# A change to a kernel

A Trainium2 kernel in raw Bass. Each change is traced through the code before it is run; then its result is given, and at the end why.

## The inputs

From the reference program:

~~~python
D_MODEL = 1024
BATCH = 1
SEQ = 512
DEPTH = 1
HEAD_DIM = 64
ROPE_DIM = HEAD_DIM // 4
ROPE_THETA = 500000.0
NORM_EPS = 1e-6
D_FF = 2816
NSA_HEADS = 8
NSA_KV_GROUPS = 2
NSA_HPG = NSA_HEADS // NSA_KV_GROUPS
CMP_BLOCK = 32
CMP_STRIDE = 16
CMP_HIDDEN = 2 * HEAD_DIM
SLC_BLOCK = 64
SLC_TOPN = 16
WIN = 512
Q_BLOCK = 128
FORCE = 1e9
DIL_PAIRS = ((128, 1), (512, 4), (2048, 16))
DIL_GROUPS = len(DIL_PAIRS)
DIL_HEADS = 4
DIL_BLOCK = 128
NSA_Q = NSA_HEADS * HEAD_DIM
NSA_KV = NSA_KV_GROUPS * HEAD_DIM
DIL_W = DIL_HEADS * HEAD_DIM
IN_SIZES = (NSA_Q, 6 * NSA_KV, 3 * NSA_HEADS, 3 * DIL_GROUPS * DIL_W, 2 * D_MODEL)
N_IN = sum(IN_SIZES)
NEG = -1e30
kernel_name = "hybrid_nsa_dilated_macaron_block"
_drawn_inputs = setup_inputs
def setup_inputs(seed: int = 0) -> dict:
    key = jax.random.key(seed)
    ks = jax.random.split(key, 20)
    f32 = jnp.float32
    def w(k, shape, fan_in):
        return jax.random.normal(k, shape, f32) * fan_in ** -0.5
    def gain(k, shape):
        return 1.0 + 0.02 * jax.random.normal(k, shape, f32)
    x = jax.random.normal(ks[0], (BATCH, SEQ, D_MODEL), f32)
    offset = jax.random.randint(ks[1], (BATCH, 1), 0, 4096, dtype=jnp.int32)
    positions = (offset + jnp.arange(SEQ, dtype=jnp.int32)[None, :]).astype(jnp.int32)
    return {
        "x": x,
        "positions": positions,
        "norm_ffn1": gain(ks[2], (DEPTH, D_MODEL)),
        "ffn1_w_in": w(ks[3], (DEPTH, D_MODEL, 2 * D_FF), D_MODEL),
        "ffn1_w_out": w(ks[4], (DEPTH, D_FF, D_MODEL), D_FF),
        "norm_mix": gain(ks[5], (DEPTH, D_MODEL)),
        "w_in": w(ks[6], (DEPTH, D_MODEL, N_IN), D_MODEL),
        "cmp_pos": 0.02 * jax.random.normal(ks[7], (DEPTH, 2, CMP_BLOCK, HEAD_DIM), f32),
        "cmp_w1": w(ks[8], (DEPTH, 2, CMP_BLOCK * HEAD_DIM, CMP_HIDDEN), CMP_BLOCK * HEAD_DIM),
        "cmp_w2": w(ks[9], (DEPTH, 2, CMP_HIDDEN, HEAD_DIM), CMP_HIDDEN),
        "w_branch_nsa": w(ks[10], (DEPTH, NSA_Q, D_MODEL), NSA_Q),
        "w_branch_dil": w(ks[11], (DEPTH, DIL_W, D_MODEL), DIL_W),
        "w_out": w(ks[12], (DEPTH, D_MODEL, D_MODEL), D_MODEL),
        "norm_ffn2": gain(ks[13], (DEPTH, D_MODEL)),
        "ffn2_w_in": w(ks[14], (DEPTH, D_MODEL, 2 * D_FF), D_MODEL),
        "ffn2_w_out": w(ks[15], (DEPTH, D_FF, D_MODEL), D_FF),
        "norm_final": gain(ks[16], (D_MODEL,)),
    }
def setup_inputs(seed=0):
    import zlib
    import numpy as np
    out = dict(_drawn_inputs(seed))
    spreads = {}
    factors = {'norm_ffn1': 6.455,
     'norm_mix': 8.0,
     'cmp_pos': 37.616,
     'norm_ffn2': 18.692,
     'norm_final': 8.163}
    for name, (base, spread) in spreads.items():
        noise = np.random.default_rng([zlib.crc32(name.encode()), seed]).standard_normal(out[name].shape)
        drawn = base * np.exp(spread * noise) if base else spread * noise
        out[name] = __import__('jax').numpy.asarray(drawn.astype(out[name].dtype))
    for name, factor in factors.items():
        out[name] = (out[name] * factor).astype(out[name].dtype)
    return out
~~~

## The kernel

This version passes the check below. Parts that the changes do not touch are left out, as marked.

~~~python
from contextlib import ExitStack
import numpy as np
import concourse.bass as bass
from concourse import mybir
ALU = mybir.AluOpType
ACT = mybir.ActivationFunctionType
AX = mybir.AxisListType
F32 = mybir.dt.float32
F32R = mybir.dt.float32r
BF16 = mybir.dt.bfloat16
I32 = mybir.dt.int32
P = 128
T = 512
D = 1024
FF = 2816
TT = T // P
KD = D // P
# ... lines 18 to 29 left out
EPS = 1e-6
# ... lines 31 to 45 left out
VCOL = 2 * P + NG
# ... lines 47 to 60 left out
    for at in (BANDCOL - NEAR, FARCOL):
# ... lines 62 to 71 left out
def build(nc, x, positions, norm_ffn1, ffn1_w_in, ffn1_w_out, norm_mix, w_in, cmp_pos, cmp_w1, cmp_w2,
# ... lines 73 to 75 left out
    with outer:
        def sem(name):
            return outer.enter_context(nc.semaphore(name))
        edge = [16512]
        def at(name, shape, offset, dt=F32):
            return nc.alloc_sbuf_tensor_at(name, shape, dt, offset=offset)
# ... lines 82 to 91 left out
        x_sums = small("x_sums", [P, 2, TT])
# ... lines 93 to 95 left out
        ROW = 18944
        RAW = ROW + 7 * 2048
# ... lines 98 to 100 left out
        def block_at(i, part=0):
            return MAIN + i * BLOCK + part * 4096
# ... lines 103 to 106 left out
        tmp_b = at("tmp_b", [P, T], ROW + 4 * 2048)
        square = at("square", [P, 2, T], ROW + 5 * 2048)
# ... lines 109 to 111 left out
        w_hi = at("w_hi", [P, 2, KD * VCOL], RAW + 2 * KD * VCOL * 4, F32R)
        w_lo = at("w_lo", [P, 2, KD * VCOL], RAW + 2 * 2 * KD * VCOL * 4, F32R)
        xT = at("xT", [P, KD, T], block_at(0))
        xg_hi = at("xg_hi", [P, KD, T], block_at(2), F32R)
        xg_lo = at("xg_lo", [P, KD, T], block_at(4), F32R)
        xs = at("xs", [P, KD, T], block_at(10))
        x_nat = at("x_nat", [P, TT, D], block_at(8))
# ... lines 119 to 126 stand in the diff
        raws = [w_raw[:, 0, 0:SLOT], w_raw[:, 1, 0:SLOT]]
        raws += [at(f"raw_{r}", [P, SLOT], block_at(12 + r))[:, :] for r in (2, 3, 4)]
        squared = at("squared", [P, KD, T], block_at(0))
        y = at("y", [P, 6, T], block_at(6))
        edge[0] = block_at(6) + 6 * T * 4
# ... lines 132 to 152 left out
        gains = vec_cols[:, 0:32].rearrange("p (n m) -> p n m", n=4)
        pos_t = vec_cols[:, 32:64].rearrange("p (v j) -> p v j", v=2)
        ident = const[:, 0:P]
        ones = const[:, P:2 * P]
# ... lines 157 to 162 left out
        ps = outer.enter_context(nc.psum_tensor("ps", [P, 8, T], F32))
# ... lines 164 to 191 left out
        U_GM, U_BR = {}, {}
# ... lines 193 to 197 left out
        for mm in range(KD // 2):
# ... lines 199 to 205 left out
        U_WO = []
        for mm in range(KD // 2):
# ... lines 208 to 211 left out
        BASE = (1, N_UNITS)
# ... lines 213 to 216 left out
        UNITS = 6
# ... lines 218 to 248 left out
        H1_BANKS, H2_BANKS = (0, 1, 4, 5), (2, 3, 6, 7)
# ... lines 250 to 272 left out
        x_squared = sem("x_after_ffn1_squared")
        pos_landed = sem("positions_landed")
        small_landed = sem("mixer_constants_landed")
# ... lines 276 to 283 stand in the diff
        var_ready = sem("variance_ready")
        std_ready = sem("std_ready")
        diag_ready = sem("rstd_diagonal_ready")
# ... lines 287 to 298 left out
        up_sems = {n: sem(f"up_{n}") for n in per_ffn}
        def up(i, name, value):
            return up_sems[name], value + i * per_ffn[name]
# ... lines 302 to 366 left out
        CH = [("t", U_CTOK, 0, "tok0"), ("t", U_CTOK, 1, "tok1"), ("t", U_K, 0, "ks"), ("t", U_K, 1, "kw")]
# ... lines 368 to 424 left out
        def filled(n):
            c, part = FILL.get(n, (0, (0, 0)))
# ... lines 427 to 493 left out
        def op_landed(eng, i, g, half):
# ... lines 495 to 500 left out
            elif kind == "D":
# ... lines 502 to 505 left out
                eng.wait_ge(raw_landed[r], value + i * RAW_COUNT[r])
            else:
                eng.wait_ge(*up(i, {1: "diff", 3: "t2_ready", 4: "t1_ready", 6: "t4_ready"}[o], n))
# ... lines 509 to 526 stand in the diff
                (at, k, c), src = piece[0], piece[1]
                p0 = piece[2] if len(piece) > 2 else 0
                rows = src.shape[0]
# ... lines 530 to 539 left out
        def load_x(eng, part, m0, m1, n):
            xv = x[0].rearrange("(t p) d -> p t d", p=P)
            for tt in range(0, TT, n):
                eng.dma_start(x_nat[:, tt:tt + n, m0 * P:m1 * P], xv[:, tt:tt + n, m0 * P:m1 * P]).then_inc(x_landed[part], 16)
# ... lines 544 to 562 left out
        def sync_up(sp, i, wi, wd):
            for kind, n, g in SEGMENTS[2:]:
# ... lines 565 to 586 left out
                else:
# ... lines 588 to 590 left out
                    sp.wait_ge(*up(i, "op_lo", 2 * (gd + 2)))
                    load_up(sp, i, n, B11, wi)
                    sp.wait_ge(*up(i, "op_lo", 2 * (gd + 3)))
# ... lines 594 to 601 stand in the diff
        def _(sp):
            load_first(sp, 0, ffn1_w_in)
            load_x(sp, 0, 0, 1, TT)
# ... lines 605 to 671 left out
        def pool_values_by_class(pl, c):
            _, _, tt, name = CH[c]
# ... lines 674 to 679 left out
        def _(pl):
# ... lines 681 to 698 left out
            pl.wait_ge(rope_done, len(ROPED))
            pl.dma_start(gain_row[:, :, :].rearrange("p a c -> p (a c)"),
                         norm_final.rearrange("(a d) -> a d", a=1).broadcast_to([P, D])).then_inc(gain_row_landed, 16)
        def act_split(act, j):
            s = j % 2
            if j >= N_UNITS:
                return
            act.wait_ge(landed[s], landed_at[j])
            if j >= 2:
                done, value = release(before_in_slot(j))
                act.wait_ge(done, value)
            else:
                act.wait_ge(*up(0, "down", 16 * 2 + 4 * (2 + j) + 4))
            w = width_of(j)
            nc.scalar.activation(w_hi[:, s, 0:w], w_raw[:, s, 0:w], ACT.Copy).then_inc(hi_ready, 1)
        def act_first_hi(act, m):
            act.wait_ge(xt_psum, m + 1)
            nc.scalar.activation(xg_hi[:, m, :], x_bank(m), ACT.Copy, scale=gains[:, 0, m:m + 1]).then_inc(g_hi, 1)
        def act_token_squares(act, tt):
            if tt:
                act.wait_ge(*up(0, "nat_squared", tt))
            for part, n in enumerate((1, 1, 2, TT)):
# ... lines 721 to 729 stand in the diff
            nc.scalar.activation(xs[:, m, :], xT[:, m, :], ACT.Copy,
                                 scale=gains[:, 2, m:m + 1]).then_inc(up_sems["xs_ready"], 1)
        def act_std(act, n):
            act.wait_ge(var_ready, n + 1)
            nc.scalar.activation(norm_s[:, 1, :], norm_s[:, 0, :], ACT.Sqrt).then_inc(std_ready, 1)
        def act_exp(act, n):
# ... lines 736 to 739 left out
            if it[0] == "cmp":
                nc.scalar.activation(probs[:, e, :], probs[:, e, :], ACT.Exp, scale=SCALE).then_inc(exp_ready, 1)
# ... lines 742 to 752 left out
            for i, at, w, m, total in parts:
                last = nc.scalar.activation(probs[:, e, i * T + at:i * T + at + w], ps[:, b + i, at:at + w], ACT.Exp,
                                            bias=stat[:, e, 1, m:m + 1], scale=-1.0,
                                            accum_out=stat[:, e, 2, total:total + 1])
# ... lines 757 to 806 left out
        def act_op_half(act, i, g, half):
# ... lines 808 to 810 left out
            part = op_part(g, half)
# ... lines 812 to 816 left out
        def act_chain(act, i, u, n, g):
# ... lines 818 to 824 left out
            elif u == 1:
                act.wait_ge(*up(i, "nat_squared", 8 if i else TT))
            nc.scalar.activation(lane(u, g, n), up_bank("y" if n == 1 else "x", g, u), ACT.Copy).then_inc(up_sems["chain_copied"], 1)
        def act_turned(act, i, u, half, g):
# ... lines 829 to 831 left out
            hi, _, bank = turned(u, half, g)
            nc.scalar.activation(hi, bank, ACT.Copy).then_inc(up_sems["p_hi"], 1)
        def act_silu22(act, i, u, g):
            act.wait_ge(*up(i, "c22", 2 * (u - 1) + g + 1))
            nc.scalar.activation(lane(u, g, 1), lane(u, g, 1), ACT.Silu,
                                 scale=rstd_col[:, 2 * g + 1:2 * g + 2]).then_inc(up_sems["silu22"], 1)
        def act_silu12(act, i, u, g):
            act.wait_ge(*up(i, "product", 14 * (u - 1) + 10 + g + 1))
            act.wait_ge(*up(i, "v11", 2 * (u - 1) + g + 1))
            nc.scalar.activation(lane(u, g, 0), up_bank("x", g, u), ACT.Silu,
                                 scale=rstd_col[:, 2 * g:2 * g + 1]).then_inc(up_sems["silu12"], 1)
        def act_sum(act, i, o):
            act.wait_ge(*up(i, "sum_ready", (S3, S1, S2, S4).index(o) + 1))
            if o == S4:
                act.wait_ge(*up(i, "plain", 1))
            elif o == S3 and i:
                act.wait_ge(wo_psum, KD)
# ... lines 849 to 855 stand in the diff
                act_op(act, i, 1)
                act_nat(act, i, 6)
# ... lines 858 to 860 left out
                nc.scalar.activation(warm[:, :], ones[:, 0:1], ACT.Silu)
            act_sum(act, i, S3)
# ... lines 863 to 871 left out
            for tt in range(TT):
                act.wait_ge(*up(i, "plain", 2 + tt))
                nc.scalar.activation(prod_lane(0, tt % 2, tt // 2), ps[:, tt, 256:512], ACT.Silu,
                                     scale=rstd_col[:, tt:tt + 1]).then_inc(up_sems["silu_plain"], 1)
# ... lines 876 to 911 left out
        def act_down(act, i, d, g0):
# ... lines 913 to 922 left out
            if i == 0 and d == 1:
                act.wait_ge(rope_args, 1)
                nc.scalar.activation(sin_t[:, :], sin_t[:, :], ACT.Sin, scale=0.5).then_inc(rope_sines, 1)
                nc.scalar.activation(cos_t[:, :], cos_t[:, :], ACT.Sin).then_inc(rope_sines, 1)
            if ends:
                nc.scalar.activation(warm[:, :], ones[:, 0:1], ACT.Sqrt)
            act_op(act, i, g0 + 3)
            if not ends:
# ... lines 931 to 945 stand in the diff
        def act_nat(act, i, m):
            act.wait_ge(*up(i, "nat_psum", m + 1))
            nc.scalar.activation(x_nat[:, :, m * P:m * P + P], ps[:, 6 + m % 2, :].rearrange("p (t c) -> p t c", c=P),
                                 ACT.Copy).then_inc(up_sems["nat_ready"], 1)
        def act_nat_squares(act, i, half):
            act.wait_ge(*up(i, "nat_ready", 4 * half + 4))
            for tt in range(TT):
                if half or tt:
                    act.wait_ge(*up(i, "nat_squared", 4 * half + tt))
                nc.scalar.activation(square[:, 0, :], x_nat[:, tt, half * T:half * T + T], ACT.Square,
                                     accum_out=x_sums[:, half, tt:tt + 1]).then_inc(up_sems["nat_squared"], 1)
# ... lines 957 to 967 left out
        def act_final(act):
            sums, var, std = last_stats[:, 0:8], last_stats[:, 8:12], last_stats[:, 12:16]
            for n, (tt, half) in enumerate(LAST_TILES):
                act.wait_ge(*up(1, "added", 16 + n + 1))
                nc.scalar.activation(squared[:, n, :], x_nat[:, tt, half * T:half * T + T], ACT.Square,
                                     accum_out=sums[:, 4 * half + tt:4 * half + tt + 1]).then_inc(fin_squares, 1)
                if half:
                    act.wait_ge(fin_var, tt + 1)
                    nc.scalar.activation(std[:, tt:tt + 1], var[:, tt:tt + 1], ACT.Sqrt).then_inc(fin_std, 1)
                    act.wait_ge(fin_rstd, tt + 1)
                    act.wait_ge(fin_gained, tt + 1)
                    nc.scalar.activation(normed[:, tt, 0:T], x_nat[:, tt, 0:T], ACT.Copy,
                                         scale=rstd_col[:, tt:tt + 1]).then_inc(fin_act, 1)
        @block.scalar
        def _(act):
# ... lines 983 to 987 left out
            nc.scalar.activation(w_hi[:, BASE[0] % 2, 0:T], raws[4][:, 0:T], ACT.Copy).then_inc(first_hi, 1)
            act.wait_ge(gains_ready, 1)
            for m in range(KD):
                act_first_hi(act, m)
                if m == 0:
                    act.wait_ge(pair_landed[0], 32)
                    nc.scalar.activation(w_hi[:, BASE[0] % 2, T:2 * T], raws[4][:, T:2 * T], ACT.Copy).then_inc(
# ... lines 995 to 1010 stand in the diff
                        act_split(act, CH[step[1]][1] + 2)
                elif step[0] == "gates":
# ... lines 1013 to 1025 left out
            for m in range(KD):
# ... lines 1027 to 1029 left out
                nc.scalar.activation(merged[m][0][:, :], gate_args(m)[0], ACT.Copy).then_inc(m_hi, 1)
# ... lines 1031 to 1045 left out
        V = nc.vector
        def dve_split(dve, j, half=None):
            s = j % 2
            if j >= N_UNITS:
                return
            w = width_of(j)
            c = slice(0, w) if half is None else slice(half * w // 2, (half + 1) * w // 2)
            dve.wait_ge(hi_ready, j + 1)
            lo = V.tensor_tensor(w_lo[:, s, c], w_raw[:, s, c], w_hi[:, s, c].bitcast(F32), ALU.subtract)
            if half != 0:
                lo.then_inc(lo_ready, 1)
        def dve_gained_lo(dve, n, m, x):
# ... lines 1058 to 1073 stand in the diff
            dve.wait_ge(std_ready, n + 1)
            link(dve, V.reciprocal(inv, std))
            link(dve, V.tensor_tensor(t, inv, inv, ALU.mult))
            link(dve, V.tensor_tensor(t, t, var, ALU.mult))
            link(dve, V.tensor_scalar(t, t, -0.5, 1.5, ALU.mult, ALU.add))
# ... lines 1079 to 1116 left out
        def dve_chunk(dve, c):
            kind, _, i, name = CH[c]
# ... lines 1119 to 1184 left out
        def dve_factor(dve, n):
# ... lines 1186 to 1201 left out
            elif it[0] == "nsa":
                _, hh, i, qts = it
# ... lines 1204 to 1247 left out
        def dve_op_half(dve, i, g, half):
            part, sl = op_part(g, half), (BASE[i] + g) % 2
# ... lines 1250 to 1289 left out
        def dve_v21(dve, i, u, g):
# ... lines 1291 to 1293 left out
            V.tensor_tensor(lane(u, g, 2), up_bank("y", g, u), lane(u, g, 2), ALU.add).then_inc(up_sems["v21"], 1)
        def dve_prod2(dve, i, u, g):
            dve.wait_ge(*up(i, "v21", 2 * (u - 1) + g + 1))
            dve.wait_ge(*up(i, "silu22", 2 * (u - 1) + g + 1))
            V.scalar_tensor_tensor(out=lane(u, g, 1), in0=lane(u, g, 2), scalar=rstd_col[:, 2 * g + 1:2 * g + 2],
                                   in1=lane(u, g, 1), op0=ALU.mult, op1=ALU.mult).then_inc(up_sems["prod2"], 1)
        def dve_prod1(dve, i, u, g):
            dve.wait_ge(*up(i, "silu12", 2 * (u - 1) + g + 1))
            dve.wait_ge(*up(i, "v11", 2 * (u - 1) + g + 1))
            V.scalar_tensor_tensor(out=lane(u, g, 3), in0=lane(u, g, 3), scalar=rstd_col[:, 2 * g:2 * g + 1],
                                   in1=lane(u, g, 0), op0=ALU.mult, op1=ALU.mult).then_inc(up_sems["prod1"], 1)
        def dve_turned(dve, i, u, half, g):
            dve.wait_ge(*up(i, "p_hi", 4 * u + 2 * half + g + 1))
            hi, lo, bank = turned(u, half, g)
            V.tensor_tensor(lo, bank, hi.bitcast(F32), ALU.subtract).then_inc(up_sems["p_lo"], 1)
        def dve_sum(dve, i, o):
            n = (S3, S1, S2, S4).index(o)
            a11, a21, a12, a22 = (by_half(xs, k, h) for k, h in ((0, 0), (0, 1), (4, 0), (4, 1)))
            if n == 0:
                dve.wait_ge(*up(i, "xs_ready", 4))
            else:
                dve.wait_ge(*up(i, "xs_ready", KD))
                dve.wait_ge(*up(i, "sum_ready", n))
            out_, x, y_, op = {S3: (s3_raw[:, :, :, :], a21, a11, ALU.subtract), S1: (a21, a21, a22, ALU.add),
                               S2: (a11, a11, a21, ALU.subtract), S4: (a12, a12, a11, ALU.add)}[o]
# ... lines 1319 to 1325 stand in the diff
                dve_sum(dve, i, S3)
                dve_op(dve, i, 1)
            for o in (S1, S2, S4) if i else (S1, S2):
# ... lines 1329 to 1332 left out
            dve_sum_lo(dve, i, S3)
# ... lines 1334 to 1341 left out
            for tt in range(TT):
                dve.wait_ge(*up(i, "silu_plain", tt + 1))
                out_ = prod_lane(0, tt % 2, tt // 2)
                V.scalar_tensor_tensor(out=out_, in0=ps[:, tt, 0:256], scalar=rstd_col[:, tt:tt + 1], in1=out_,
                                       op0=ALU.mult, op1=ALU.mult).then_inc(up_sems["prod2" if tt % 2 else "prod1"], 1)
# ... lines 1347 to 1414 left out
        def dve_add(dve, i, d, half, tt):
            if (i, d) == (1, 2):
                dve.wait_ge(*up(i, "down", 16 * d + 8 + LAST_TILES.index((tt, half)) + 1))
            else:
# ... lines 1419 to 1426 stand in the diff
        def dve_down(dve, i, d, g0):
            u = 2 * d + 1
            ends = after("D", d) is None
# ... lines 1430 to 1444 left out
            for tt in range(TT):
                dve_add(dve, i, d, 0, tt)
            if i == 0 and d < 2:
                dve_rope_tables(dve, d)
# ... lines 1449 to 1460 stand in the diff
                dve_diff(dve, i, u + 1)
                dve_op(dve, i, g0 + 4)
                for tt in range(TT):
                    dve_add(dve, i, d, 1, tt)
        def dve_segments(dve, i):
            for kind, n, g0 in SEGMENTS:
                {"P": dve_plain, "U": dve_unit, "D": dve_down}[kind](dve, i, n, g0)
        def dve_operands(dve, i):
            for m in range(KD):
                dve.wait_ge(wo_psum, m + 1)
                V.tensor_tensor(xT[:, m, :], ps[:, wo_bank(m), :], xT[:, m, :], ALU.add).then_inc(x_new, 1)
# ... lines 1472 to 1476 left out
        def dve_final(dve):
            sums, var, std, inv, t = (last_stats[:, a:a + n] for a, n in ((0, 8), (8, 4), (12, 4), (16, 4), (20, 4)))
            dve.wait_ge(gain_row_landed, 16)
            for n, (tt, half) in enumerate(LAST_TILES):
# ... lines 1481 to 1483 left out
                if half == 0:
                    V.tensor_tensor(x_nat[:, tt, 0:T], x_nat[:, tt, 0:T], gain_row[:, 0, :], ALU.mult).then_inc(fin_gained, 1)
# ... lines 1486 to 1499 left out
        def _(dve):
            V.memset(warm[:, :], 0.0)
            V.memset(tmp_b[:, :], 0.0).then_inc(cleared, 1)
# ... lines 1503 to 1509 left out
            for m in range(KD):
                dve_gained_lo(dve, 0, m, x_bank(m))
                V.tensor_scalar(xs[:, m, :], x_bank(m), gains[:, 0, m:m + 1], None,
                                ALU.mult).then_inc(up_sems["xs_ready"], 1)
                if m == 0:
                    dve.wait_ge(up_sems["op_hi"], 1)
                    V.tensor_tensor(w_lo[:, BASE[0] % 2, T:2 * T], raws[4][:, T:2 * T],
                                    w_hi[:, BASE[0] % 2, T:2 * T].bitcast(F32), ALU.subtract).then_inc(up_sems["op_lo"], 1)
                if m in (1, 3, 7):
                    dve_op_half(dve, 0, (m // 2 + 1) // 2 if m < 7 else 1, 1 if m != 3 else 0)
                if m == 3:
                    dve_sum(dve, 0, S3)
# ... lines 1522 to 1534 stand in the diff
                    dve_chunk(dve, 1)
                    dve_split(dve, 2)
                elif step[0] == "chunk":
                    c = step[1]
                    if step[-1] != (0, KD // 2):
                        dve_chunk(dve, c)
                        if ends_unit(c) and c != C_Q + 3:
                            dve_split(dve, CH[c][1] + 2)
# ... lines 1543 to 1556 left out
            for m in range(KD):
# ... lines 1558 to 1566 left out
                V.tensor_tensor(ga, ga, gb, ALU.add).then_inc(merged_ready, 1)
# ... lines 1568 to 1583 left out
        mm = nc.tensor.matmul
        def three_pass(out, pairs, before=None, first=True, final=True):
            for i, ((ah, al), (bh, bl)) in enumerate(pairs):
                if before:
                    before(i)
                mm(out, ah, bh, start=(first and i == 0), stop=False)
                mm(out, ah, bl, start=False, stop=False)
                last = mm(out, al, bh, start=False, stop=(final and i == len(pairs) - 1))
            return last
        def wtile(s, at, c=P):
# ... lines 1594 to 1600 stand in the diff
        def part_of(hi_lo):
            return hi_lo[0][:, :], hi_lo[1][:, :]
        def moving(k):
            return xg_hi[:, k, :], xg_lo[:, k, :]
        def two_products(out, sl, before, low=None):
            for k in range(KD):
                before(k)
                (hi, lo), weights = moving(k), [wtile(sl, (i * KD + k) * P) for i in range(2)]
                for i in range(2):
                    mm(out[i], weights[i][0], hi, start=(k == 0), stop=False)
# ... lines 1611 to 1614 left out
                for i in range(2):
                    last = mm(out[i], weights[i][0], lo, start=False, stop=(k == KD - 1))
                    if k == KD - 1:
                        yield last
        def pe_first_transposes(pe, m0, m1):
            for m in range(m0, m1):
                part = m if m < 2 else 2 if m < 4 else 3
                pe.wait_ge(x_landed[part], 16 * (1, 1, 2, TT)[part])
                if m == 3:
# ... lines 1624 to 1634 stand in the diff
            pe.wait_ge(*up(i, "op_lo", 2 * g + half + 1))
        def pe_turn(pe, i, u, half):
            for g in range(2):
# ... lines 1638 to 1640 left out
                elif i:
                    pe.wait_ge(*up(i, "nat_ready", KD))
# ... lines 1643 to 1646 left out
                last.then_inc(up_sems["transposed"], 1)
        def pe_bank_free(pe, i, u, o, g):
            n, (kind, was) = u - 1, before_unit(u)
            if o == 0:
                if kind == "P":
                    pe.wait_ge(*up(i, "prod2" if g else "prod1", 1))
                elif kind == "D":
                    pe.wait_ge(*up(i, "added", 8 * was + 4 + g + 1))
                else:
                    pe.wait_ge(*up(i, "silu12", 2 * (n - 1) + g + 1))
            elif o == 1:
                if kind == "P":
                    pe.wait_ge(*((x_new, KD) if i else up(i, "xs_ready", KD)))
                elif kind == "D":
                    pe.wait_ge(*up(i, "added", 8 * was + 6 + g + 1))
# ... lines 1662 to 1672 left out
        def pe_plain(pe, i, u, g0):
# ... lines 1674 to 1676 left out
            for k in range(KD):
                sl, half = (BASE[i] + k // 4) % 2, k % 4 // 2
# ... lines 1679 to 1687 left out
                wh, wl = (w[:, sl, (k % 4) * T:(k % 4) * T + T] for w in (w_hi, w_lo))
                if k == KD - 1:
                    pe.wait_ge(g_lo, KD * norm + KD)
                    for tt in range(TT):
# ... lines 1692 to 1694 left out
                        mm(ps[:, tt, :], xg_lo[:, k, tokens], wh, start=False, stop=True).then_inc(up_sems["plain"], 1)
# ... lines 1696 to 1703 left out
                if k == 3:
                    last.then_inc(up_sems["plain"], 1)
                if i == 0 and k == KD - 2:
                    pe_other_gains(pe)
        def pe_unit(pe, i, u, g0):
            n = cols_of(u)
            for o in range(7):
                sl = (BASE[i] + g0 + o) % 2
                if u == 1 and o in SUMS:
                    pe.wait_ge(*up(i, "a_lo", SUMS.index(o) + 1))
                for g in range(2):
                    pe_bank_free(pe, i, u, o, g)
                    bank = up_bank("z" if o == 2 else "y" if o in (1, 6) else "x", g, u)
                    for k in range(4):
# ... lines 1718 to 1724 stand in the diff
                        last = mm(bank, al, wh, start=False, stop=(k == 3), skip_group_check=goes_on)
                    last.then_inc(up_sems["product"], 1)
                if u > 1 and u % 2 and o < 2:
# ... lines 1728 to 1730 left out
        def pe_down_tile(pe, i, d, g0, o, tt, bank, start, stop):
            sl, part = (BASE[i] + g0 + o) % 2, 2 * d + down_part(i, d, o)[0]
            nk = ktiles_of(part)
# ... lines 1734 to 1741 stand in the diff
            last.then_inc(up_sems["down"], 1)
        def pe_down(pe, i, d, g0):
            u = 2 * d + 1
# ... lines 1745 to 1748 left out
            for o in range(2 if ends_all else 4):
                if not ends_all and o == 1:
                    pe.wait_ge(*up(i, "p_lo", 4 * (u + 1)))
                for tt in range(TT):
                    if o == 0 and tt < 2:
                        pe.wait_ge(*up(i, "silu12", 2 * (u - 1) + tt + 1))
                    elif o == 0:
                        pe.wait_ge(*up(i, "v21", 2 * (u - 1) + tt - 1))
                    elif o == 2:
                        pe.wait_ge(*up(i, "added", 8 * d + tt + 1))
                    elif ends_all and tt < 2:
                        pe.wait_ge(*up(i, "v11", 2 * (u - 1) + tt + 1))
                    elif ends_all:
                        pe.wait_ge(*up(i, "p_lo", 4 * u + 2 + tt - 1))
                    bank = ps[:, (H2_BANKS if ends_all and o else H1_BANKS)[tt], :]
# ... lines 1764 to 1772 stand in the diff
                    pe_down_tile(pe, i, d, g0, 2 + h, tt, ps[:, (H2_BANKS if h else H1_BANKS)[tt], :], False, True)
# ... lines 1774 to 1788 stand in the diff
                pe.wait_ge(*up(i, "nat_ready", m - 1))
            for tt in range(TT):
                last = nc.tensor.transpose(ps[:, 6 + m % 2, tt * P:tt * P + P], xT[:, m, tt * P:tt * P + P], ident)
            last.then_inc(up_sems["nat_psum"], 1)
        def pe_chunk(pe, c, part=(0, KD)):
            kind, u, i, name = CH[c]
            sl = u % 2
            bank = ps[:, bank_of(c), :]
            if part[0] == 0 and c == N_PRE:
# ... lines 1798 to 1817 left out
        def pe_scores(pe, n, part=0):
# ... lines 1819 to 1838 left out
            if it[0] == "nsa":
                _, hh, i, qts = it
# ... lines 1841 to 1852 left out
            _, hp, c = it
# ... lines 1854 to 1898 left out
        def pe_values(pe, n):
# ... lines 1900 to 1908 left out
            if it[0] == "nsa":
                _, hh, i, qts = it
# ... lines 1911 to 1921 left out
            _, hp, c = it
# ... lines 1923 to 1936 left out
        def pe_fill(pe, n):
            c, part = FILL[n]
# ... lines 1939 to 1966 left out
        def pe_merge_gate(pe, m, i):
            sl = U_GM[m] % 2
# ... lines 1969 to 1972 left out
        def _(pe):
            pe.wait_ge(cleared, 1)
            for _ in range(3):
                mm(ps[:, 6, :], tmp_b[:, 0:P], tmp_b[:, :], start=True, stop=True)
            pe.wait_ge(const_landed, 16)
            pe.wait_ge(gain_landed, 16)
            nc.tensor.transpose(ps[:, 7, 0:KD], vec_rows[0:KD, :], ident[0:KD, 0:KD]).then_inc(gains_psum, 1)
            pe_first_transposes(pe, 0, 1)
            pe_segments(pe, 0)
            for step in STEPS:
                if step[0] == "first_chunks":
# ... lines 1984 to 1992 stand in the diff
                elif step[0] == "chunk":
                    c = step[1]
# ... lines 1995 to 1998 left out
                elif step[0] == "hidden":
                    pe.wait_ge(tok_ready, 1)
                    pe.wait_ge(var_ready, 2)
# ... lines 2002 to 2007 left out
                elif step[0] == "hidden_t":
                    pe.wait_ge(hid_ready, 1)
                    nc.tensor.transpose(ps[:, 7, 256:256 + P], hid[:, :], ident).then_inc(hidt_psum, 1)
# ... lines 2011 to 2055 left out
            sl = U_WO[0] % 2
# ... lines 2057 to 2063 left out
            for m in range(2, KD):
                sl = U_WO[m // 2] % 2
# ... lines 2066 to 2094 left out
~~~

## The check

Each version is built for the chip and then run in the instruction-level simulator with its race detector on. The run must end, and the outputs must be finite and agree with the reference within bounds. A version can fail by a data race, a semaphore race, a deadlock, NaN or inf, wrong values, a read of memory that it has not written, or a refusal by the build. The simulator fills memory that was never written with NaN and refuses most reads of bytes that still belong to an earlier tile.

## Change 1, to the kernel above

~~~diff
--- before.py
+++ after.py
@@ -119,8 +119,9 @@
         normed = at("normed", [P, TT, D], block_at(2))
         A11, S3, A12, S2, S1, S4, A22 = range(7)
         SUMS = (S3, S2, S1, S4)
-        sum_hi = {o: at(f"sum_hi_{o}", [P, 4, 2, P], block_at(b), F32R) for o, b in ((S3, 13), (S1, 1), (S2, 0))}
-        sum_lo = {o: at(f"sum_lo_{o}", [P, 4, 2, P], block_at(b, 1), F32R) for o, b in ((S3, 13), (S1, 1), (S2, 0))}
+        sum_at = (((S3, 13), (S1, 9), (S2, 8)), ((S3, 13), (S1, 1), (S2, 0)))
+        sum_hi = [{o: at(f"sum_hi_{i}_{o}", [P, 4, 2, P], block_at(b), F32R) for o, b in sum_at[i]} for i in range(2)]
+        sum_lo = [{o: at(f"sum_lo_{i}_{o}", [P, 4, 2, P], block_at(b, 1), F32R) for o, b in sum_at[i]} for i in range(2)]
         pu_hi = [at(f"pu_hi_{u}", [P, 4, T], block_at(b), F32R) for u, b in enumerate((10, 6))]
         pu_lo = [at(f"pu_lo_{u}", [P, 4, T], block_at(b), F32R) for u, b in enumerate((11, 7))]
         scratch = at("scratch", [P, 4, T], block_at(12))
@@ -276,8 +277,9 @@
         tokens_landed = sem("shifted_tokens_landed")
         out_landed = sem("out_landed")
         xt_psum = sem("x_transposed_in_psum")
-        turned_psum = sem("x_after_ffn1_transposed_in_psum")
-        x_feature = sem("x_after_ffn1_copied")
+        x_copied = sem("x_features_copied")
+        x_summed = sem("x_after_ffn1_squares_summed")
+        square_sums = sem("x_after_ffn1_square_sums_in_psum")
         x_new = sem("residual_ready")
         g_hi = sem("xg_hi_ready")
         g_lo = sem("xg_lo_ready")
@@ -509,18 +511,18 @@
         def op_part(g, half):
             w = op_raw(g).shape[1] // 2
             return slice(half * w, (half + 1) * w)
-        def a_part(o, k, g):
-            if o in sum_hi:
-                return sum_hi[o][:, k, g, :], sum_lo[o][:, k, g, :]
+        def a_part(i, o, k, g):
+            if o in sum_hi[i]:
+                return sum_hi[i][o][:, k, g, :], sum_lo[i][o][:, k, g, :]
             kt, tile = {A11: (k, 2 * g), A12: (4 + k, 2 * g), S4: (k, 2 * g + 1), A22: (4 + k, 2 * g + 1)}[o]
             return tuple(t[:, kt, tile * P:tile * P + P] for t in (xg_hi, xg_lo))
         def by_half(t, kt, half):
             return t[:, kt:kt + 4, :].rearrange("p k (g h t) -> p h k g t", g=2, h=2)[:, half]
-        def sum_parts(o):
+        def sum_parts(i, o):
             raw = s3_raw[:, :, :, :] if o == S3 else by_half(xs, *{S1: (0, 1), S2: (0, 0), S4: (4, 0)}[o])
             if o == S4:
                 return raw, by_half(xg_hi, 0, 1), by_half(xg_lo, 0, 1)
-            return raw, sum_hi[o][:, :, :, :], sum_lo[o][:, :, :, :]
+            return raw, sum_hi[i][o][:, :, :, :], sum_lo[i][o][:, :, :, :]
         block = outer.enter_context(nc.Block())
         def load(sp, j, s, pieces):
             for piece in pieces:
@@ -594,8 +596,6 @@
                     load_up(sp, i, n, B12, wi)
                     sp.wait_ge(*up(i, "op_lo", 2 * (gd + 4)))
                     load_up(sp, i, n, B22, wi)
-        def turned_bank(m):
-            return ps[:, (2, 3, 6, 7, 4, 5, 6, 7)[m], :]
         def x_bank(m):
             return ps[:, 4 + m % 4, :]
         @block.sync
@@ -721,9 +721,15 @@
                 act.wait_ge(x_landed[part], 16 * n)
             nc.scalar.activation(square[:, :, :].rearrange("p a c -> p (a c)"), x_nat[:, tt, :], ACT.Square,
                                  accum_out=x_sums[:, 0, tt:tt + 1]).then_inc(up_sems["nat_squared"], 1)
-        def act_turned_hi(act, m):
-            act.wait_ge(turned_psum, m + 1)
-            nc.scalar.activation(xg_hi[:, m, :], turned_bank(m), ACT.Copy, scale=gains[:, 1, m:m + 1]).then_inc(g_hi, 1)
+        def act_first_copy(act, m):
+            act.wait_ge(*up(0, "xs_ready", m + 1))
+            nc.scalar.activation(xT[:, m, :], x_bank(m), ACT.Copy).then_inc(x_copied, 1)
+        def act_mix(act, m):
+            act.wait_ge(*up(0, "added", 16 + m + 1))
+            nc.scalar.activation(xg_hi[:, m, :], xT[:, m, :], ACT.Copy, scale=gains[:, 1, m:m + 1]).then_inc(g_hi, 1)
+            if m >= 2:
+                act.wait_ge(x_summed, m - 1)
+            nc.scalar.activation(square[:, m % 2, :], xT[:, m, :], ACT.Square).then_inc(x_squared, 1)
         def act_gain(act, m):
             act.wait_ge(x_new, m + 1)
             nc.scalar.activation(xg_hi[:, m, :], xT[:, m, :], ACT.Copy, scale=gains[:, 2, m:m + 1]).then_inc(g_hi, 1)
@@ -849,7 +855,7 @@
             elif i:
                 act.wait_ge(*up(i, "nat_psum", KD))
                 act.wait_ge(g_lo, 3 * KD)
-            raw, hi, _ = sum_parts(o)
+            raw, hi, _ = sum_parts(i, o)
             nc.scalar.activation(hi, raw, ACT.Copy).then_inc(up_sems["a_hi"], 1)
         def act_plain(act, i, u, g0):
             if i:
@@ -931,15 +937,8 @@
                 act_op(act, i, g0 + 4)
             elif i == 0:
                 for m in range(4):
-                    act_turned_hi(act, m)
+                    act_mix(act, m)
                 act_split(act, 0)
-                for half in range(2):
-                    for tt in range(TT):
-                        act.wait_ge(*up(i, "added", 8 * d + 4 * half + tt + 1))
-                        if half or tt:
-                            act.wait_ge(x_squared, 4 * half + tt)
-                        nc.scalar.activation(square[:, 0, :], x_nat[:, tt, half * T:half * T + T], ACT.Square,
-                                             accum_out=x_sums[:, half, tt:tt + 1]).then_inc(x_squared, 1)
         def act_segments(act, i):
             for kind, n, g0 in SEGMENTS:
                 {"P": act_plain, "U": act_unit, "D": act_down}[kind](act, i, n, g0)
@@ -995,16 +994,21 @@
                         up_sems["op_hi"], 1)
                 if m in (1, 3, 7):
                     act_op_half(act, 0, (m // 2 + 1) // 2 if m < 7 else 1, 1 if m != 3 else 0)
+                if m in (1, 3):
+                    act_first_copy(act, m - 1)
+                    act_first_copy(act, m)
                 if m in (5, 7):
                     act_token_squares(act, m - 5)
                     act_token_squares(act, m - 4)
+            for m in range(4, KD):
+                act_first_copy(act, m)
             act_segments(act, 0)
             for step in STEPS:
                 if step[0] == "first_chunks":
+                    for m in range(4, KD):
+                        act_mix(act, m)
+                    act_split(act, 1)
                     act_std(act, 1)
-                    for m in range(4, KD):
-                        act_turned_hi(act, m)
-                    act_split(act, 1)
                     act_split(act, 2)
                 elif step[0] == "chunk":
                     if step[-1] != (0, KD // 2) and ends_unit(step[1]):
@@ -1058,16 +1062,25 @@
             dve.wait_ge(g_hi, KD * n + m + 1)
             V.scalar_tensor_tensor(out=xg_lo[:, m, :], in0=x, scalar=gains[:, n, m:m + 1], in1=xg_hi[:, m, :].bitcast(F32),
                                    op0=ALU.mult, op1=ALU.subtract).then_inc(g_lo, 1)
-        def dve_feature(dve, m):
-            V.tensor_copy(xT[:, m, :], turned_bank(m)).then_inc(x_feature, 1)
+        def dve_square_sum(dve, m):
+            dve.wait_ge(x_squared, m + 1)
+            if m:
+                dve.wait_ge(x_summed, m)
+                V.tensor_tensor(tmp_b[:, :], tmp_b[:, :], square[:, m % 2, :], ALU.add).then_inc(x_summed, 1)
+            else:
+                V.tensor_copy(tmp_b[:, :], square[:, 0, :]).then_inc(x_summed, 1)
         def dve_var(dve, n):
             var = norm_s[:, 0, :]
-            if n:
-                dve.wait_ge(*((x_squared, 8) if n == 1 else up(1, "nat_squared", 8)))
+            sums = x_sums[:, 0, :]
+            if n == 1:
+                dve.wait_ge(square_sums, 1)
+                sums = ps[:, 6, 0:P].rearrange("p (t c) -> p t c", c=32)[:, :, 0]
+            elif n:
+                dve.wait_ge(*up(1, "nat_squared", 8))
                 link(dve, V.tensor_tensor(x_sums[:, 0, :], x_sums[:, 0, :], x_sums[:, 1, :], ALU.add))
             else:
                 dve.wait_ge(*up(0, "nat_squared", TT))
-            V.tensor_scalar(var, x_sums[:, 0, :], 1.0 / D, EPS, ALU.mult, ALU.add).then_inc(var_ready, 1)
+            V.tensor_scalar(var, sums, 1.0 / D, EPS, ALU.mult, ALU.add).then_inc(var_ready, 1)
         def dve_rstd(dve, n):
             var, std, inv, t = (norm_s[:, i, :] for i in range(4))
             dve.wait_ge(var_ready, n + 1)
@@ -1319,7 +1332,7 @@
             V.tensor_tensor(out_, x, y_, op).then_inc(up_sems["sum_ready"], 1)
         def dve_sum_lo(dve, i, o):
             dve.wait_ge(*up(i, "a_hi", SUMS.index(o) + 1))
-            raw, hi, lo = sum_parts(o)
+            raw, hi, lo = sum_parts(i, o)
             V.tensor_tensor(lo, raw, hi.bitcast(F32), ALU.subtract).then_inc(up_sems["a_lo"], 1)
         def dve_plain(dve, i, u, g0):
             if i:
@@ -1419,8 +1432,13 @@
                 dve.wait_ge(*up(i, "down", 16 * d + 4 * (2 * half + 1) + tt + 1))
             if d:
                 dve.wait_ge(*up(i, "added", 8 * (d - 1) + 4 * half + tt + 1))
-            elif i:
-                dve.wait_ge(*up(i, "nat_ready", KD))
+            else:
+                dve.wait_ge(*(up(i, "nat_ready", KD) if i else (x_copied, KD)))
+            if i == 0:
+                m = 4 * half + tt
+                V.scalar_tensor_tensor(out=xT[:, m, :], in0=ps[:, H1_BANKS[tt], :], scalar=0.5, in1=xT[:, m, :],
+                                       op0=ALU.mult, op1=ALU.add).then_inc(up_sems["added"], 1)
+                return
             cols = slice(half * T, half * T + T)
             V.scalar_tensor_tensor(out=x_nat[:, tt, cols], in0=ps[:, (H2_BANKS if half and (i, d) == (1, 2) else H1_BANKS)[tt], :], scalar=0.5, in1=x_nat[:, tt, cols],
                                    op0=ALU.mult, op1=ALU.add).then_inc(up_sems["added"], 1)
@@ -1449,12 +1467,13 @@
             dve_op(dve, i, g0 + 3)
             if ends and i == 0:
                 for m in range(4):
-                    dve.wait_ge(turned_psum, m + 1)
-                    dve_gained_lo(dve, 1, m, turned_bank(m))
-                    dve_feature(dve, m)
+                    dve_gained_lo(dve, 1, m, xT[:, m, :])
+                    dve_square_sum(dve, m)
                 dve_split(dve, 0)
-                for tt in range(TT):
-                    dve_add(dve, i, d, 1, tt)
+                for m in range(4, KD):
+                    dve_add(dve, i, d, 1, m - 4)
+                    dve_gained_lo(dve, 1, m, xT[:, m, :])
+                    dve_square_sum(dve, m)
             if not ends:
                 if i == 0 and d:
                     dve_rope_tables(dve, 2)
@@ -1522,13 +1541,9 @@
             dve_segments(dve, 0)
             for step in STEPS:
                 if step[0] == "first_chunks":
+                    dve_split(dve, 1)
                     dve_var(dve, 1)
                     dve_rstd(dve, 1)
-                    for m in range(4, KD):
-                        dve_gained_lo(dve, 1, m, turned_bank(m))
-                    for m in range(4, KD):
-                        dve_feature(dve, m)
-                    dve_split(dve, 1)
                 elif step[0] == "row":
                     dve_row(dve)
                     dve_chunk(dve, 0)
@@ -1594,7 +1609,6 @@
             return w_hi[:, s, at:at + c], w_lo[:, s, at:at + c]
         def pe_row(pe):
             pe.wait_ge(diag_ready, 1)
-            pe.wait_ge(x_feature, KD)
             for tt in range(TT):
                 last = mm(ps[:, 6, tt * P:tt * P + P], ones, tmp_a[:, tt * P:tt * P + P], start=True, stop=True)
             last.then_inc(row_psum, 1)
@@ -1624,11 +1638,13 @@
                     pe.wait_ge(gains_ready, 1)
                 if m > 3:
                     pe.wait_ge(*up(0, "xs_ready", m - 3))
+                    pe.wait_ge(x_copied, m - 3)
                 for tt in range(TT):
                     last = nc.tensor.transpose(x_bank(m)[:, tt * P:tt * P + P], x_nat[:, tt, m * P:m * P + P], ident)
                 last.then_inc(xt_psum, 1)
         def pe_other_gains(pe):
             pe.wait_ge(*up(0, "xs_ready", KD))
+            pe.wait_ge(x_copied, KD)
             pe.wait_ge(vec_landed, 16 * 4)
             nc.tensor.transpose(ps[:, 7, 0:64], vec_rows[:, :], ident[0:64, 0:64]).then_inc(more_gains, 1)
         def pe_op_ready(pe, i, g, half):
@@ -1718,7 +1734,7 @@
                         if g == 0 and k % 2 == 0:
                             pe_op_ready(pe, i, g0 + o, k // 2)
                         wh, wl = (w[:, sl, k * n:k * n + n] for w in (w_hi, w_lo))
-                        ah, al = a_part(o, k, g)
+                        ah, al = a_part(i, o, k, g)
                         goes_on = o > 2
                         mm(bank, ah, wh, start=(k == 0 and not goes_on), stop=False, skip_group_check=goes_on)
                         mm(bank, ah, wl, start=False, stop=False, skip_group_check=goes_on)
@@ -1734,8 +1750,12 @@
             for k in range(nk):
                 if tt == 0 and k % (nk // 2) == 0:
                     pe_op_ready(pe, i, g0 + o, k // (nk // 2))
-                ph, pl = (p[part % 2][:, k, tt * P:tt * P + P] for p in (pu_hi, pu_lo))
-                wh, wl = (w[:, sl, k * T:k * T + T] for w in (w_hi, w_lo))
+                if i == 0:
+                    ph, pl = (w[:, sl, k * T + tt * P:k * T + tt * P + P] for w in (w_hi, w_lo))
+                    wh, wl = (p[part % 2][:, k, :] for p in (pu_hi, pu_lo))
+                else:
+                    ph, pl = (p[part % 2][:, k, tt * P:tt * P + P] for p in (pu_hi, pu_lo))
+                    wh, wl = (w[:, sl, k * T:k * T + T] for w in (w_hi, w_lo))
                 mm(bank, ph, wh, start=(k == 0 and start), stop=False)
                 mm(bank, ph, wl, start=False, stop=False)
                 last = mm(bank, pl, wh, start=False, stop=(stop and k == nk - 1))
@@ -1764,9 +1784,6 @@
                     pe_down_tile(pe, i, d, g0, o, tt, bank, ends_all or o % 2 == 0, not ends_all and o % 2 == 1)
                     if o == 0 and tt in ((1,) if d == 0 else (0, 2)):
                         pe_turn(pe, i, u, 1 if d == 0 else tt // 2)
-                    elif i == 0 and d == 2 and o == 2 and tt == 0:
-                        pe.wait_ge(*up(0, "added", 8 * d + 4))
-                        pe_turn_x(pe, 0)
             if ends_all:
                 pe.wait_ge(*up(i, "p_lo", 4 * (u + 1)))
                 for tt, h in LAST_TILES:
@@ -1774,15 +1791,11 @@
         def pe_segments(pe, i):
             for kind, n, g0 in SEGMENTS:
                 {"P": pe_plain, "U": pe_unit, "D": pe_down}[kind](pe, i, n, g0)
-        def pe_turn_x(pe, m0):
-            for m in range(m0, m0 + 4):
-                if m == 0:
-                    pe.wait_ge(*up(0, "v21", 2 * (UNITS - 1)))
-                elif m == 6:
-                    pe.wait_ge(x_feature, 4)
-                for tt in range(TT):
-                    last = nc.tensor.transpose(turned_bank(m)[:, tt * P:tt * P + P], x_nat[:, tt, m * P:m * P + P], ident)
-                last.then_inc(turned_psum, 1)
+        def pe_square_sums(pe):
+            pe.wait_ge(x_summed, KD)
+            for tt in range(TT):
+                last = mm(ps[:, 6, 32 * tt:32 * tt + 32], tmp_b[:, tt * P:tt * P + P], ones[:, 0:32], start=True, stop=True)
+            last.then_inc(square_sums, 1)
         def pe_nat(pe, i, m):
             pe.wait_ge(x_new, m + 1)
             if m >= 2:
@@ -1984,9 +1997,8 @@
                     pe.wait_ge(lo_ready, 1)
                     pe.wait_ge(*up(0, "added", 16 + 4 + 2))
                     def operands(k):
-                        if k == 2:
-                            pe.wait_ge(*up(0, "added", 24))
-                            pe_turn_x(pe, 4)
+                        if k == 6:
+                            pe_square_sums(pe)
                         pe.wait_ge(g_lo, KD + k + 1)
                     for last in two_products((ps[:, 0, :], ps[:, 1, :]), 0, operands):
                         last.then_inc(proj_psum, 1)
~~~

### Trace

1. The diff, hunk by hunk.
- `sum_hi`/`sum_lo` become per-FFN: for i = 0, S1 moves to block 9 and S2 to block 8; i = 1 keeps blocks 1 and 0.
- Semaphores `turned_psum`, `x_feature` go; `x_copied`, `x_summed`, `square_sums` come.
- `a_part`, `sum_parts` take `i`; `turned_bank` goes.
- `act_first_copy` copies `x_bank(m)` (banks 4-7) to `xT[:, m, :]`; `act_mix` writes `xg_hi` and `square[:, m % 2, :]` from `xT`.
- `act_sum` passes `i`.
- `act_down`, last segment: `act_mix` 0-3; the `x_nat` squares go.
- ScalarE main: copies 0-3 inside the loop, 4-7 after it; `act_mix` 4-7 in `first_chunks`.
- `dve_square_sum` accumulates into `tmp_b`; `dve_var(1)` reads bank 6.
- `dve_add` for i = 0 adds `H1_BANKS[tt]` into `xT`.
- `dve_down` tail interleaves adds 4-7, `xg_lo` and square sums; `dve_split(1)` moves ahead of `dve_var(1)`.
- `pe_row` loses `x_feature`; `pe_first_transposes` and `pe_other_gains` gain `x_copied` waits.
- `pe_down_tile` swaps operands for i = 0; `pe_turn_x` is replaced by `pe_square_sums` (bank 6, at k = 6).

2. Block layout. `xT` is 8·512·4 = 16384 bytes a partition from `block_at(0)` and `xg_hi` starts at `block_at(2)`, so `xT` covers blocks 0-1. `x_nat` is 4·1024·4 = 16384 bytes from `block_at(8)`, and `xs` starts at block 10, so `x_nat` covers blocks 8-9. Each sum is 4·2·128·4 = 4096 bytes. The FFN1 sums for S2 and S1 therefore now lie on `x_nat` (S2 on tokens tt 0-1, S1 on tt 2-3), and `xT` is free to live through FFN1.

3. Who reads `x_nat` before those sums are written? TensorE in `pe_first_transposes` (`x_nat[:, tt, m * P:m * P + P]`, m 0-7), and ScalarE in `act_token_squares` (`x_nat[:, tt, :]`, each adding 1 to `nat_squared`, tt 0-3).

4. The TensorE reads. `act_sum` waits on `sum_ready`; `dve_sum` for n ≥ 1 waits `xs_ready` ≥ 8. `xs_ready` m+1 comes after `dve_gained_lo`, which waits `g_hi` m+1, which follows `xt_psum` m+1. All eight transposes are thus complete before S1 or S2 is written, and this side is closed.

5. The ScalarE reads. ScalarE issues squares for tt 0, 1 at m = 5 and tt 2, 3 at m = 7. Each waits `nat_squared` ≥ tt, so square 3 starts after square 2 is complete. Blocks of tt 0-1 are then safe for S2. Who waits for `nat_squared` ≥ 4 before S1 overwrites tt 3?
- `act_sum(0, S1)`: `sum_ready` ≥ 2, then `o == S4` no, `o == S3 and i` no, `elif i` no. No `nat_squared` wait.
- `act_chain` waits `nat_squared` ≥ TT only at u = 1, inside `act_unit`, after the plain segment where the sums sit.
- `dve_var(0)` waits for it on VectorE, at a place left out.

6. Which bytes? `sum_hi[0][S1]` is block 9 part 0, which is tt 2; `sum_lo[0][S1]` is part 1, which is tt 3. So the ScalarE write of hi S1 meets square 2, and square 3's wait `nat_squared` ≥ 3 on the same engine closes it. That corrects step 5. The tt 3 bytes are written by VectorE in `dve_sum_lo`, after `a_hi` for S1. That increment comes from a ScalarE instruction issued after square 3, and the Trainium skill's "PSUM — Partial Sum Buffer" states the ScalarE queue is strict FIFO. Whether `dve_var(0)` precedes it is left out, so this stays a small open risk.

7. New ScalarE reads of PSUM. `act_first_copy(m)` waits `xs_ready` ≥ m+1, so VectorE has finished both reads of `x_bank(m)`. Does VectorE read the same bank again? Only for m+4, after TensorE's `x_copied` ≥ m+1 wait (m = 4 needs 1, m = 7 needs 4). No bank is shared. Cycle? Copies 0, 1 at m = 1 need `xs_ready` 2, which needs `g_hi` 2, already issued. Transposes 6, 7 need copies 2, 3, issued at m = 3 after `act_op_half`, the same depth as before.

8. Late copies 4-7 read banks 4-7 after the loop. Which TensorE writes reach those banks next? `pe_plain` writes `ps[:, tt, :]`, banks 0-3. `pe_other_gains` writes bank 7 and waits `x_copied` ≥ 8 at k = 6 of `pe_plain`; every later unit or turn follows that wait. Can it deadlock? ScalarE reaches copy 7 after squares needing only DMA and `xs_ready` 8; VectorE at m = 7 needs `op_hi`, issued earlier. The waits inside `act_op_half` are partly left out, but they stand in the loop at k < 6 depth.

9. Down projection for i = 0. `ph` is w[k, 128 columns tt], `wh` is `pu[:, k, :]` (512 tokens), so the bank holds features by tokens. Weights for half h give features 512h + 128tt, which is m = 4·half + tt. All banks are `H1_BANKS` since `ends_all` belongs to (1, 2). `pe_turn` for d = 0 writes half 1 after tt 1 at o = 0; whether that half means k tiles or tokens is left out. `p_lo` ≥ 4(u+1) at o = 1 and `down_part` suggest separate parts per o, and the old code read all four token tiles at o = 0. The waits before o = 0 are left out.

10. Tail. `added` 17-20 come from half 0; `act_mix` 0-3 follows. m = 2 waits `x_summed` ≥ 1, which VectorE gives after `g_hi` 9 and `x_squared` 1. VectorE then runs `dve_split(0)`, needing `hi_ready` 1 from `act_split(0)`. Add m = 4 gives `added` 21, `act_mix(4)` gives `g_hi` 13, and so on to `added` 24 and `x_summed` 8. TensorE needs `added` 22 and `g_lo` 9+k; at k = 6 `x_summed` 8 needs only ScalarE and VectorE. There is no cycle.

11. `square` reuse. Against the token squares, the first Square waits through `act_chain`'s `nat_squared` ≥ 4. Slot m%2 is rewritten after `x_summed` ≥ m−1. `tmp_b` was read by the warm-up matmuls, long complete. Other later `tmp_b` users are left out.

12. Bank 6. `pe_square_sums` gives [128 tokens, 32] per tt; the step-32 view picks column 32·tt, matching `var` [P, 4]. As to earlier readers of bank 6, `x_summed` 8 follows all VectorE work of FFN1. Four `start=True` groups clear bits only, with no accumulation. They sit in bank 6 while groups in banks 0, 1 stay open, which is independent. `pe_row` rewrites bank 6 after `diag_ready`, downstream of `dve_var(1)`.

13. Weighing. No printed line gives a certain fault. The riskiest new access is the FFN1 sums on `x_nat`, closed by `xs_ready` ≥ 8 and square 3's `nat_squared` wait, with only tt 3 resting on ScalarE order. The forecast is a pass, a data race being the likeliest alternative.

Verdict before the run: it passes the check (chance of passing: 62 in 100).

### Result

The version passed the check. It also gave the right result on a Trainium2 chip.

## Why change 1 passed

A near version failed with a data race:

~~~text
PsumBankConflict: PSUM bank conflict (core 0): Activation READ(ps) and the earlier DVE READ(ps) both use PSUM bank 4, partitions 0-31, and nothing orders them: the earlier instruction is DVE instruction #6 and engine Activation is only synchronized with DVE instructions through #5.
[cut]
~~~

From that version to this one:

~~~diff
--- before.py
+++ after.py
@@ -723,5 +723,5 @@
                                  accum_out=x_sums[:, 0, tt:tt + 1]).then_inc(up_sems["nat_squared"], 1)
         def act_first_copy(act, m):
-            act.wait_ge(xt_psum, m + 1)
+            act.wait_ge(*up(0, "xs_ready", m + 1))
             nc.scalar.activation(xT[:, m, :], x_bank(m), ACT.Copy).then_inc(x_copied, 1)
         def act_mix(act, m):
@@ -995,5 +995,5 @@
                 if m in (1, 3, 7):
                     act_op_half(act, 0, (m // 2 + 1) // 2 if m < 7 else 1, 1 if m != 3 else 0)
-                if m % 2:
+                if m in (1, 3):
                     act_first_copy(act, m - 1)
                     act_first_copy(act, m)
@@ -1001,4 +1001,6 @@
                     act_token_squares(act, m - 5)
                     act_token_squares(act, m - 4)
+            for m in range(4, KD):
+                act_first_copy(act, m)
             act_segments(act, 0)
             for step in STEPS:
~~~

The most fragile place is the new ScalarE read of PSUM in `act_first_copy`. It reads `x_bank(m)`, which VectorE also reads twice, in `dve_gained_lo` and in the `tensor_scalar` into `xs` that raises `xs_ready`. The deciding rule comes from the Trainium skill's "PSUM — Partial Sum Buffer": two engines on one bank and quadrant at once collide, reads against reads included.

The near version waited only on `xt_psum`, m + 1. That orders the copy after TensorE's transposes but not after VectorE. The message names an Activation read and an earlier DVE read of bank 4. `x_bank(0)` is bank 4, so the pair is likely copy 0 against the `xs` read at m = 0.

This version waits `act.wait_ge(*up(0, "xs_ready", m + 1))`, raised by VectorE's last read of that bank. VectorE's next read of it, for m + 4, comes after `pe.wait_ge(x_copied, m - 3)`, which for transpose m + 4 asks for m + 1 and so for copy m. `act_first_hi` reads the same bank in the passing kernel; there `dve.wait_ge(g_hi, KD * n + m + 1)` holds VectorE behind it. Copies 4 to 7 now stand after the loop, and `pe.wait_ge(x_copied, KD)` keeps bank 7 unwritten until they finish. The near version on a chip: not run.

The trace in hindsight. Step 7 decided it: it names the `xs_ready` wait and counts `x_copied` correctly. Step 5 is right that square 3 starts after square 2 is complete, but it looks in `act_sum` for the write of S1 over tt 3; that hi write is part 0, tt 2, and tt 3 is written by `dve_sum_lo`, as step 6 corrects. Step 8's "they stand in the loop at k < 6 depth" is not shown, because the waits of `act_op_half` are left out; k there counts the steps of `pe_plain`, so the call at m = 7 does not refute it. The pass settles, for the simulator, the tt 3 doubt of step 6 and the deadlock doubts. Steps 6, 8, 9, 11 and 12 rested on left-out lines; step 13 ranked the sums above the bank read.

To carry over. When a change adds a second engine's read of a PSUM bank, check that it waits on the other reading engine's last access to that bank, or that the other engine's read waits on it, since waits on TensorE's write alone leave the two reads unordered. Check also that the bank's next writer waits for the new read.
